# One decode step of a hybrid recurrent model with gated linear attention

A Trainium2 kernel in Tile, and a series of changes to it. Each change is traced through the code, then its result is given.

The kernel carries 512 prompt tokens and 8 sample tokens (`N` = 520) through two layers. `project` streams each weight group by DMA into a `raw` tile, splits it into a high and a low F32R part (`whi`, `wlo`, two slots per tag, one unit ahead), and accumulates three matmul products per K tile in a PSUM tile that an evacuation function reads. `tick` weaves side generators such as `pair_core` between the matmuls, and waits between engines follow from the recorded tile accesses. `phase` and `fn` add order-only edges that keep each `fn` activation behind the load of its table set and ahead of the next load. In the default mode, layer 1 always runs as `layer1(True)`; when `flag` is 0, a `tc.If` block reloads `h` from `h_d`, normalises it again and runs `layer1(False)`.

## The inputs

The reference program's inputs, by name, type and shape:

~~~text
x_prompt: float32 [1, 512, 1024]
x_sample: float32 [8, 1, 1024]
p_prompt: float32 [2, 1, 512, 256]
p_sample: float32 [2, 8, 1, 256]
state_a_h: float32 [1, 8, 1024]
state_a_conv: float32 [1, 8, 3, 1024]
state_b_ssm: float32 [1, 8, 16, 64, 128]
state_b_conv: float32 [1, 8, 3, 1536]
state_c: float32 [1, 8, 16, 128, 128]
norm_w: float32 [2, 1024]
norm_f: float32 [1024]
ab_w_in: float32 [1, 1024, 4624]
a_conv_w: float32 [1, 4, 1024]
a_conv_b: float32 [1, 1024]
a_w_r: float32 [1, 8, 128, 128]
a_b_r: float32 [1, 1024]
a_w_i: float32 [1, 8, 128, 128]
a_b_i: float32 [1, 1024]
a_lam: float32 [1, 1024]
b_conv_w: float32 [1, 4, 1536]
b_conv_b: float32 [1, 1536]
b_dt_bias: float32 [1, 16]
b_a_log: float32 [1, 16]
b_d: float32 [1, 16]
b_norm_w: float32 [1, 1024]
ab_w_out: float32 [1, 2048, 1024]
c_w_in: float32 [1, 1024, 8192]
c_lb: float32 [2, 2048]
c_norm_w: float32 [1, 2048]
c_w_out: float32 [1, 2048, 1024]
ple_proj: float32 [2, 256, 1024]
ple_gate: float32 [2, 1024, 1024]
~~~

## The kernel

This version passes the check below. Parts that the changes do not touch are left out, as marked.

~~~python
import math
from collections import deque
from contextlib import ExitStack
import concourse.bass as bass
import concourse.tile as tile
from concourse import mybir
from concourse.masks import make_identity
from concourse._compat import with_exitstack
F32 = mybir.dt.float32
F32R = mybir.dt.float32r
U32 = mybir.dt.uint32
I32 = mybir.dt.int32
AF = mybir.ActivationFunctionType
ALU = mybir.AluOpType
AX = mybir.AxisListType
PSUM = bass.MemoryType.PSUM
DRAM = bass.MemoryType.DRAM
MUL, ADD, SUB, MAX, MIN = ALU.mult, ALU.add, ALU.subtract, ALU.max, ALU.min
T = 512
NS = 8
N = T + NS
HN = N // 2
D = 1024
KT = D // 128
NH = 16
CH = 128
NCH = T // CH
EPS = 1e-6
LN2 = math.log(2.0)
LB_FAST = math.exp(-1.1)
SPLIT_AHEAD, EVAC_AHEAD = 400, 200
LEV = [64, 32, 16, 8, 4, 2, 1]
SETS = {"E": "exp_and_others", "L": "natural_log", "S": "sigmoid_and_others", "Q": "sqrt_and_others",
        "U": "silu_and_others"}
@with_exitstack
def hybrid_decode_step_kernel(ctx: ExitStack, tc: tile.TileContext, I, O, mode="both"):
    nc = tc.nc
    act, dve, pool, pe, sp = nc.scalar, nc.vector, nc.gpsimd, nc.tensor, nc.sync
    cst = ctx.enter_context(tc.tile_pool(name="cst", bufs=1))
    wp = ctx.enter_context(tc.tile_pool(name="wp", bufs=2))
    big = ctx.enter_context(tc.tile_pool(name="big", bufs=1))
    psm = ctx.enter_context(tc.tile_pool(name="psm", bufs=2, space=PSUM))
    psa = ctx.enter_context(tc.tile_pool(name="psa", bufs=4, space=PSUM))
    drp = ctx.enter_context(tc.tile_pool(name="drp", bufs=1, space=DRAM))
    def ctile(shape, name, dt=F32):
        return cst.tile(shape, dt, tag=name, name=name)
    def mmps(name):
        return psm.tile([128, 2, 512], F32, tag="mm", name=name)
    def axps(name):
        return psa.tile([128, 512], F32, tag="ax", name=name)
    def halves(ap):
        return ap.rearrange("p (a b) -> p a b", a=2)
    def ps520(ps):
        return ps[:, :, :HN]
    def bc(ap, shape):
        return ap.to_broadcast(shape)
    def tt(out, a, b, op):
        dve.tensor_tensor(out=out, in0=a, in1=b, op=op)
    def stt(out, a, s, b, op0, op1):
        dve.scalar_tensor_tensor(out=out, in0=a, scalar=s, in1=b, op0=op0, op1=op1)
    def ts(out, a, s1, op0, s2=None, op1=None, eng=None):
        eng = eng or dve
        if op1 is None:
            eng.tensor_scalar(out=out, in0=a, scalar1=s1, scalar2=None, op0=op0)
        else:
            eng.tensor_scalar(out=out, in0=a, scalar1=s1, scalar2=s2, op0=op0, op1=op1)
    ph = {"head": None, "ops": []}
    NOSYNC = mybir.DependencyInfo(mybir.DependencyClass.NoSync, mybir.DependencyReason.DATA)
    def phase(s):
        inst = act.preload_act_table_set(SETS[s]).ins
        for o in ph["ops"]:
            tc.add_manual_dep(inst, o.name, NOSYNC, reason="table set")
        ph["head"], ph["ops"] = inst, [inst]
    def phase_reset():
        ph["head"], ph["ops"] = None, []
    def fn(out, in_, func, **kw):
        inst = act.activation(out, in_, func, **kw).ins
        tc.add_manual_dep(inst, ph["head"].name, NOSYNC, reason="table set")
        ph["ops"].append(inst)
    l0 = tc.tile_pool(name="l0", bufs=1)
    lp = l0.__enter__()
    def slot(tag, name, shape=None, dt=F32):
        return lp.tile(shape or [128, KT, N], dt, tag=tag, name=name)
    def ltile(shape, name, dt=F32):
        return lp.tile(shape, dt, tag=name, name=name)
    groups, units = [], []
    def add_weights(ap, k0, kk, c0, ncols, uc):
        for c in range(c0, c0 + ncols, 2 * uc):
            g = len(groups)
            w = min(2 * uc, c0 + ncols - c)
            groups.append((ap, k0, kk, c, w))
            for s in range(0, w, uc):
                units.append((g, s, uc, kk))
    raw_of, split_of = {}, {}
    state = {"g": 0}
    def load_group():
        g = state["g"]
        if g >= len(groups):
            return
        state["g"] += 1
        ap, k0, kk, c, w = groups[g]
        r = wp.tile([128, 2048], F32, tag="raw", name=f"wraw{g}")
        v = r[:, :kk * w].rearrange("p (k c) -> p k c", k=kk)
        sp.dma_start(out=v, in_=ap[k0 * 128:(k0 + kk) * 128, c:c + w].rearrange("(k p) c -> p k c", p=128))
        raw_of[g] = v
    def split_unit(u):
        if u >= len(units) or u in split_of:
            return
        g, s, uc, kk = units[u]
        while state["g"] <= min(g + 1, len(groups) - 1):
            load_group()
        v = raw_of[g][:, :, s:s + uc]
        hi = wp.tile([128, 1024], F32R, tag="whi", name=f"whi{u}")
        lo = wp.tile([128, 1024], F32R, tag="wlo", name=f"wlo{u}")
        hv = hi[:, :kk * uc].rearrange("p (k c) -> p k c", k=kk)
        lv = lo[:, :kk * uc].rearrange("p (k c) -> p k c", k=kk)
        with tc.high_priority(offset=SPLIT_AHEAD):
            act.copy(hv, v)
            tt(lv, v, hv.bitcast(F32), SUB)
        split_of[u] = (hv, lv)
    w_in0, w_out0 = I["ab_w_in"][0], I["ab_w_out"][0]
    w_in1, w_out1 = I["c_w_in"][0], I["c_w_out"][0]
    sec = {}
    def section(name, *a):
        sec[name] = len(units)
        add_weights(*a)
    section("proj0", I["ple_proj"][0], 0, 2, 0, 1024, 512)
    section("ax", w_in0, 0, 8, 0, 1024, 128)
# ... lines 129 to 137 left out
        section(f"f{pr}", w_in1, 0, 8, 2048 + c, 256, 128)
        section(f"g{pr}", w_in1, 0, 8, 6144 + c, 256, 128)
        section(f"v{pr}", w_in1, 0, 8, 4096 + c, 256, 128)
        section(f"q{pr}", w_in1, 0, 8, c, 256, 128)
        if pr in (2, 4, 6):
            section(f"o{pr}", w_out1, 4 * (pr // 2 - 1), 4, 0, 1024, 256)
    section("o7", w_out1, 12, 2, 0, 1024, 512)
    section("o8", w_out1, 14, 2, 0, 1024, 512)
    section("pg1", I["ple_gate"][1], 0, 8, 0, 1024, 128)
    side = deque()
    credit = [0.0]
    rate = [1.0]
    def tick(n=1.0):
        credit[0] += n * rate[0]
        while credit[0] >= 1.0:
            credit[0] -= 1.0
            while side:
                try:
                    next(side[0])
                    break
                except StopIteration:
                    side.popleft()
    def drain():
        credit[0] = 0.0
        while side:
            try:
                next(side[0])
            except StopIteration:
                side.popleft()
    def project(u, m, pair, kmap, evac, name):
        split_unit(u)
        if m == 0:
            split_unit(u + 1)
        hw, lw = split_of[u]
        xh, xl = pair
        ps = mmps(name)
        nk = len(kmap)
        c = slice(m * 128, (m + 1) * 128)
        for k in range(nk):
            for i, (w, x) in enumerate(((hw, xh), (hw, xl), (lw, xh))):
                for h in range(2):
                    pe.matmul(ps[:, h, :HN], lhsT=w[:, k, c], rhs=x[:, kmap[k], h * HN:(h + 1) * HN],
                              start=(k == 0 and i == 0), stop=(k == nk - 1 and i == 2))
            tick()
        with tc.high_priority(offset=EVAC_AHEAD):
            evac(ps)
    K8 = list(range(8))
    def load_pk(tag, layer):
        pk = slot(tag, f"pk{layer}", [128, 4160])
        sp.dma_start(out=pk[:, :1024].rearrange("p (i d) -> p i d", i=4),
                     in_=I["p_prompt"][layer, 0].rearrange("(i p) d -> p i d", p=128))
        sp.dma_start(out=pk[:NS, 1024:1280], in_=I["p_sample"][layer].rearrange("b o d -> (b o) d"))
        return pk
    def split_pk(pk, tag, layer):
        pp = slot(tag, f"pp{layer}", [128, 4, N], F32R)
        for k in range(2):
            ps = mmps(f"pT{layer}{k}")
            for i in range(4):
                pe.transpose(ps[:, 0, i * 128:(i + 1) * 128], pk[:, i * 256 + k * 128:i * 256 + (k + 1) * 128], ident)
            pe.transpose(ps[:, 1, :NS], pk[:NS, 1024 + k * 128:1024 + (k + 1) * 128], ident[:NS, :NS])
            for s, d in ((ps[:, 0, :], slice(0, T)), (ps[:, 1, :NS], slice(T, N))):
                act.copy(pp[:, k, d], s)
                tt(pp[:, 2 + k, d], s, pp[:, k, d].bitcast(F32), SUB)
        return pp[:, :2], pp[:, 2:]
    x_p, x_s = I["x_prompt"], I["x_sample"]
    pk0 = load_pk("bx", 0)
    load_group()
    xt = slot("z", "xt", [128, 4, D])
    for i in range(4):
        sp.dma_start(out=xt[:, i, :], in_=x_p[0, i * 128:(i + 1) * 128, :])
    htmp = big.tile([128, 4160], F32, tag="h", name="htmp")
    xs8 = htmp[:NS, :D]
    sp.dma_start(out=xs8, in_=x_s.rearrange("b o d -> (b o) d"))
    NR1, NR2 = 124, 80
    prow = ltile([128, 2, 128], "prow")
    def rows(j, r0, ap):
        act.dma_start(out=prow[r0:r0 + ap.shape[0], j, :], in_=ap)
    rows(1, 0, I["norm_w"].rearrange("l (t p) -> (l t) p", p=128))
    rows(1, 16, I["norm_f"].rearrange("(t p) -> t p", p=128))
# ... lines 217 to 225 left out
    rows(0, 112, I["b_conv_b"].rearrange("o (t p) -> (o t) p", p=128))
    ident = ctile([128, 128], "ident")
    make_identity(nc, ident)
    cc = ctile([128, 8], "cc")
    pool.memset(cc[:, 0:1], 2.0 ** -116)
    tiny = cc[:, 0:1]
    nhalf = ctile([128, 16], "nhalf")
    pool.memset(nhalf, -0.5)
    ones = ctile([128, 128], "ones")
    pool.memset(ones, 1.0)
    def select(t, pattern, base, cm, fill):
        pool.affine_select(out=t, in_=t, pattern=pattern, compare_op=ALU.is_ge, fill=fill, base=base,
                           channel_multiplier=cm)
    pt = ctile([128, 2, 128], "pt")
    def params(j, nr):
        ps = axps(f"pt{j}")
        pe.transpose(ps[:, :nr], prow[:nr, j, :], ident[:nr, :nr])
        dve.tensor_copy(pt[:, j, :nr], ps[:, :nr])
    def P1(r, n=1):
        return pt[:, 0, r:r + n]
    def P2(r, n=1):
        return pt[:, 1, r:r + n]
    def rsqrt_mean(dst, src, n, width):
        ts(dst, src, 1.0 / n, MUL, EPS, ADD)
        pool.tensor_tensor(out=dst, in0=dst, in1=nhalf[:, :width], op=ALU.pow)
    pl_d = [drp.tile([128, KT, N], F32, tag=f"pl{i}", name=f"pl{i}_d") for i in range(2)]
    def embed(layer, pk, pptag, sttag):
        PP = split_pk(pk, pptag, layer)
        stg = slot(sttag, f"plt{layer}")
        def mk(j):
            def f(ps):
                act.copy(halves(stg[:, j]), ps520(ps))
                if j % 4 == 3:
                    pool.dma_start(out=pl_d[layer][:, j - 3:j + 1], in_=stg[:, j - 3:j + 1])
            return f
        for j in range(8):
            project(sec[f"proj{layer}"] + j // 4, j % 4, PP, [0, 1], mk(j), f"pl{layer}{j}")
# ... lines 263 to 271 left out
    xnh = big.tile([128, KT, N], F32R, tag="p0", name="xnh")
    xnl = big.tile([128, KT, N], F32R, tag="p1", name="xnl")
# ... lines 274 to 289 left out
    XN = (xnh, xnl)
# ... lines 291 to 295 left out
    BC = bcs[:, :4 * N].rearrange("p (t n) -> p t n", t=4)
    btok = bcs[:, 4 * N:4 * N + 1024].rearrange("p (c g n) -> p c g n", c=4, g=2)
    RW = T + 3 + NS
# ... lines 299 to 301 left out
    LC = ltile([128, 20, 11], "LC")
# ... lines 303 to 306 left out
    SC = htmp[:, 1024:1504].rearrange("p (t b k) -> p t b k", t=20, b=NS)
# ... lines 308 to 319 left out
    act.dma_start(out=dtw, in_=w_in0[:, 4608:4624].rearrange("(k p) c -> p k c", p=128))
    act.copy(dtwh, dtw)
    tt(dtwl, dtw, dtwh.bitcast(F32), SUB)
    hb = ltile([128, 3, NH], "hb")
    act.dma_start(out=hb[:, 0, :], in_=I["b_dt_bias"][0].partition_broadcast(128))
    act.dma_start(out=hb[:, 1, :], in_=I["b_a_log"][0].partition_broadcast(128))
# ... lines 326 to 335 left out
    def log1p_of(z, n, name):
        t = ltile([128, 4, n], name)
        s, s2, q, r = t[:, 0], t[:, 1], t[:, 2], t[:, 3]
        ts(s, z, 2.0, ADD)
        dve.reciprocal(q, s)
        tt(s, z, q, MUL)
        tt(s2, s, s, MUL)
        ts(q, s2, 1.0 / 17.0, MUL)
        for c in (15, 13, 11, 9, 7, 5, 3):
            stt(q, q, 1.0 / c, s2, ADD, MUL)
        stt(r, q, 1.0, s, ADD, MUL)
        ts(r, r, 2.0, MUL)
        return r
    def accurate_exp(t, k):
        fn(t, t, AF.Exp, scale=1.0 / (1 << k))
        for _ in range(k):
            tt(t, t, t, MUL)
    phase("E")
    lamt = ltile([128, 3, 8], "lamt")
    act.activation(lamt[:, 0], P1(56, 8), AF.Abs)
    ts(lamt[:, 0], lamt[:, 0], -1.0, MUL)
    accurate_exp(lamt[:, 0], 5)
    l1p_ = log1p_of(lamt[:, 0], 8, "lam_s")
    ts(lamt[:, 1], P1(56, 8), -1.0, MUL, 0.0, MAX)
    tt(lamt[:, 1], lamt[:, 1], l1p_, ADD)
    ts(lamt[:, 2], lamt[:, 1], 8.0, MUL)
    ts(lamt[:, 1], lamt[:, 1], -8.0, MUL)
    c8 = [lamt[:, 1, j:j + 1] for j in range(8)]
    nc8 = [lamt[:, 2, j:j + 1] for j in range(8)]
    aneg = hb[:, 2, :]
    dve.tensor_copy(aneg, hb[:, 1, :])
    accurate_exp(aneg, 5)
    ts(aneg, aneg, -1.0, MUL)
    lbt = ctile([128, 10, NH], "lbt")
    mx, e0, e1, sm, lb, omlb, lb60, oml60, lbf, omf = (lbt[:, i] for i in range(10))
    tt(mx, P2(32, 16), P2(48, 16), MAX)
    tt(e0, P2(32, 16), mx, SUB)
    tt(e1, P2(48, 16), mx, SUB)
    accurate_exp(lbt[:, 1:3], 5)
    tt(sm, e0, e1, ADD)
    dve.reciprocal(sm, sm)
    tt(lb, e1, sm, MUL)
    tt(omlb, e0, sm, MUL)
    ts(lb60, lb, 2.0 ** 60, MUL, 2.0 ** -60, MAX)
    ts(oml60, omlb, 2.0 ** 60, MUL)
    flag = ctile([1, 1], "flag", I32)
    fl = ctile([128, 4], "fl")
    dve.tensor_reduce(out=fl[:, 0:1], in_=lb, axis=AX.X, op=MIN)
    psf = axps("flag")
    pe.transpose(psf[:1, :128], fl[:, 0:1], ident)
    dve.tensor_reduce(out=fl[:1, 1:2], in_=psf[:1, :128], axis=AX.X, op=MIN)
    ts(fl[:1, 2:3], fl[:1, 1:2], LB_FAST, ALU.is_ge)
    dve.tensor_copy(flag, fl[:1, 2:3])
    pe.matmul(psf[:, 128:129], lhsT=ones[:1, :], rhs=fl[:1, 2:3], start=True, stop=True)
    ts(fl[:, 3:4], psf[:, 128:129], -0.6, MUL, 0.6, ADD)
    ts(lbf, lb, fl[:, 3:4], MAX)
    ts(fl[:, 2:3], fl[:, 3:4], -1.0, MUL, 1.0, ADD)
    ts(omf, omlb, fl[:, 2:3], MIN)
    def conv(raw, dst, w3, w2, w1, w0, b):
        act.activation(dst, raw[:, 3:3 + T], AF.Identity, scale=w3, bias=b)
        for s, w in ((2, w2), (1, w1), (0, w0)):
            stt(dst, raw[:, s:s + T], w, dst, MUL, ADD)
    def evac_raw(ps, i, lc):
        raw = raws[i % 2]
        act.copy(halves(raw[:, 3:3 + N]), ps520(ps))
        pool.tensor_copy(LC[:, lc, :], raw[:, T:T + 11])
        return raw
    xa = slot("xa", "xa")
    lr = slot("w", "lr")
    lg = slot("acy", "lg")
    lt = slot("z", "lt")
    def gates(j):
        for w, dst, b in ((wr, lr, 40), (wi, lg, 48)):
            ps = mmps(f"g{j}{b}")
            for h in range(2):
                pe.matmul(ps[:, h, :HN], lhsT=w[:, j, :], rhs=xa[:, j, h * HN:(h + 1) * HN], start=True, stop=True)
            fn(halves(dst[:, j]), ps520(ps), AF.Sigmoid, bias=P1(b + j))
            yield
        fn(lt[:, j], lr[:, j], AF.Tanh, scale=nc8[j])
        tt(lg[:, j], lg[:, j], xa[:, j], MUL)
        yield
    def evac_ax(j):
        def f(ps):
            raw = evac_raw(ps, j, j)
            conv(raw, xa[:, j, :T], P1(24 + j), P1(16 + j), P1(8 + j), P1(j), P1(32 + j))
            s = xa[:, j, T:]
            ts(s, LC[:, j, 3:], P1(24 + j), MUL, P1(32 + j), ADD)
            for k in (2, 1, 0):
                stt(s, SC[:, j, :, k], P1(8 * k + j), s, MUL, ADD)
            side.append(gates(j))
        return f
    phase("S")
    rate[0] = 0.5
    for j in range(8):
        project(sec["ax"] + j, 0, XN, K8, evac_ax(j), f"ax{j}")
    ahs = ltile([128, 8, 9], "ahs")
    def lru():
        phase("E")
        for j in range(8):
            fn(lr[:, j], lr[:, j], AF.Exp, scale=c8[j])
            vtmp = cst.tile([128, N], F32, tag="sgt", name=f"vtmp{j}", bufs=2)
            act.activation(vtmp, lr[:, j], AF.Square)
            stt(lt[:, j], vtmp, 1.0, lt[:, j], ADD, MUL)
            yield
        phase("Q")
# ... lines 441 to 450 left out
        aho = cst.tile([16, D], F32, tag="misc", name="aho")
# ... lines 452 to 460 left out
    def silu_xbc(j):
        dst = bx[:, j, :T] if j < 8 else BC[:, j - 8, :T]
        fn(dst, dst, AF.Silu)
        yield
    def evac_xbc(j):
        def f(ps):
            raw = evac_raw(ps, j, 8 + j)
            dst = bx[:, j, :T] if j < 8 else BC[:, j - 8, :T]
            conv(raw, dst, P1(100 + j), P1(88 + j), P1(76 + j), P1(64 + j), P1(112 + j))
            side.append(silu_xbc(j))
        return f
# ... lines 472 to 484 left out
    def wb(k):
        return bc(P1(64 + 12 * k, 12).unsqueeze(2), [128, 12, NS])
# ... lines 487 to 500 left out
    acsT_d = drp.tile([64, 128], F32, tag="acsT", name="acsT_d")
    sb_d = drp.tile([32, 128], F32, tag="sbd", name="sb_d")
# ... lines 503 to 512 left out
    def h64(ap, n=8):
        return ap.rearrange("p (h d) -> p h d", h=n)
    def load_acs(c):
        pool.dma_start(out=abc, in_=acsT_d[c * 16:(c + 1) * 16, :].partition_broadcast(128))
    def ssd_start():
# ... lines 518 to 547 left out
        spread = cst.tile([16, D], F32, tag="misc", name="spread")
# ... lines 549 to 621 left out
    def ssd_end():
        for hf in range(2):
            pst = axps(f"sp{hf}")
            for j in range(4):
                f = hf * 4 + j
                pe.transpose(pst[:, j * 128:(j + 1) * 128], S0[:, f * 128:(f + 1) * 128], ident)
            act.copy(xdt[:, hf * 512:(hf + 1) * 512], pst)
            yield
        pool.dma_start(out=O["bs_p"].rearrange("o b (j e) p n -> (e p) (o b j) n", e=2),
                       in_=xdt.rearrange("p (j n) -> p j n", j=8))
    agr = big.tile([128, KT, N], F32, tag="h", name="agr")
    zs = slot("z", "zs")
    def evac_copy(dst):
        def mk(j):
            def f(ps):
                act.copy(halves(dst[:, j]), ps520(ps))
            return f
        return mk
    def silu_gate(t):
        phase("U")
        for j in range(0, 8, 2):
            fn(t[:, j:j + 2], t[:, j:j + 2], AF.Silu)
            yield
    def ssd_a():
        yield from ssd_start()
        yield from ssd_chunk(0)
        yield from ssd_chunk(1)
    def ssd_b():
        yield from silu_gate(agr)
        phase("E")
        yield from ssd_chunk(2)
        for j in range(4):
            tt(xa[:, j], xa[:, j], agr[:, j], MUL)
        yield from ssd_chunk(3)
        for j in range(4, 8):
            tt(xa[:, j], xa[:, j], agr[:, j], MUL)
        yield from ssd_end()
# ... lines 659 to 669 left out
    aoh = big.tile([128, KT, N], F32R, tag="p0", name="aoh")
    aol = big.tile([128, KT, N], F32R, tag="p1", name="aol")
# ... lines 672 to 716 left out
    def row_rstd(dst, acc, n, name):
        ps = axps(name)
        for i in range(5):
            t0 = i * 128 if i < 4 else N - 128
            pe.matmul(ps[:, i:i + 1], lhsT=acc[:, t0:t0 + 128], rhs=ones[:, 0:1], start=True, stop=True)
        r = cst.tile([128, 8], F32, tag="rr", name="r" + name)
        rsqrt_mean(r[:, :5], ps[:, :5], n, 5)
        dg = sqt.rearrange("p a n -> p (a n)")[:, :640].rearrange("p (i n) -> p i n", i=5)
        tt(dg, bc(ident.unsqueeze(1), [128, 5, 128]), bc(r[:, :5].unsqueeze(2), [128, 5, 128]), MUL)
        ps = mmps(name + "b")
        for i in range(4):
            pe.matmul(ps[:, 0, i * 128:(i + 1) * 128], lhsT=ones, rhs=dg[:, i], start=True, stop=True)
        pe.matmul(ps[:, 1, :NS], lhsT=ones, rhs=dg[:, 4, 120:], start=True, stop=True)
        act.copy(dst[:, :T], ps[:, 0, :])
        act.copy(dst[:, T:], ps[:, 1, :NS])
# ... lines 732 to 750 left out
    def b_pairs():
        boh = slot("w", "boh", dt=F32R)
        bol = slot("acy", "bol", dt=F32R)
        boh_.extend((boh, bol))
        for f in range(8):
            act.copy(boh[:, f], bx[:, f])
            tt(bol[:, f], bx[:, f], boh[:, f].bitcast(F32), SUB)
            yield
    def ssd_rest():
        d = {}
        yield from silu_gate(zs)
        yield from ssd_sample(range(4), d)
        yield from b_out(0)
        yield from ssd_sample(range(4, 8), d)
        yield from b_out(1)
        yield from b_pairs()
    h = big.tile([128, KT, N], F32, tag="h", name="h")
# ... lines 768 to 773 left out
    def add_x():
# ... lines 775 to 777 left out
        xq = cst.tile([16, D], F32, tag="misc", name="xq")
# ... lines 779 to 792 left out
    def add_split(hh, hl):
        def mk(j):
            def f(ps):
                tt(halves(h[:, j]), halves(h[:, j]), ps520(ps), ADD)
                act.copy(hh[:, j], h[:, j])
                tt(hl[:, j], h[:, j], hh[:, j].bitcast(F32), SUB)
            return f
        return mk
    for _ in add_x():
        pass
    pl0 = slot("z", "pl0")
    sp.dma_start(out=pl0, in_=pl_d[0])
    ev = add_split(hph, hpl)
    for j in range(8):
        project(sec["out0b"] + j, 0, tuple(boh_), K8, ev(j), f"ob{j}")
    acy2 = load_pk("acy", 1)
    def conv_states():
        cvo = acy2[:, 1280:3840]
        for q in range(5):
            ps = axps(f"lc{q}")
            for i in range(4):
                pe.transpose(ps[:11, i * 128:(i + 1) * 128], LC[:, q * 4 + i, :], ident)
            dve.tensor_copy(cvo[:11, q * 512:(q + 1) * 512], ps[:11, :])
            yield
        for nm, a, w, src in (("ac", 0, 1024, "state_a_conv"), ("bc", 1024, 1536, "state_b_conv")):
            pool.dma_start(out=O[nm + "_p"][0, 0], in_=cvo[0:3, a:a + w])
            pool.dma_start(out=O[nm + "_s"][0][:, 2, :], in_=cvo[3:11, a:a + w])
            pool.dma_start(out=O[nm + "_s"][0][:, 0:2, :], in_=I[src][0][:, 1:3, :])
    def evac_pg(pl, after):
        def mk(j):
            def f(ps):
                sg = cst.tile([128, N], F32, tag="sgt", name=f"sgt{j}", bufs=2)
                fn(halves(sg), ps520(ps), AF.Sigmoid)
                tt(sg, sg, pl[:, j], MUL)
                tt(h[:, j], h[:, j], sg, ADD)
                after(j)
            return f
        return mk
    def sq_acc(j):
        if j == 0:
            act.activation(acc1, h[:, j], AF.Square)
        else:
            act.activation(sqt[:, j % 2], h[:, j], AF.Square)
            tt(acc1, acc1, sqt[:, j % 2], ADD)
    phase("S")
    side.append(conv_states())
    rate[0] = 0.2
    ev = evac_pg(pl0, sq_acc)
    for j in range(8):
        project(sec["pg0"] + j, 0, (hph, hpl), K8, ev(j), f"pg0{j}")
    drain()
    embed(1, acy2, "xa", "w")
    xh1 = big.tile([128, KT, N], F32R, tag="p0", name="xh1")
    xl1 = big.tile([128, KT, N], F32R, tag="p1", name="xl1")
    XN = (xh1, xl1)
    h_d = drp.tile([128, KT, N], F32, tag="h_d", name="h_d")
    if mode == "both":
        pool.dma_start(out=h_d, in_=h)
    def norm1(name):
        row_rstd(acc1, acc1, D, name)
        for j in range(8):
            t = sqt[:, j % 2]
            stt(t, h[:, j], P2(8 + j), acc1, MUL, MUL)
            act.copy(xh1[:, j], t)
            tt(xl1[:, j], t, xh1[:, j].bitcast(F32), SUB)
    norm1("n1")
    l0.__exit__(None, None, None)
    vsd = drp.tile([NH, NS, 128], F32, tag="vsd", name="vsd")
    st_in, st_out = I["state_c"][0], O["c_s"][0]
    def c4(ap):
        return ap.rearrange("p (c t) -> p c t", c=NCH)
    def layer1(fast):
        l1 = tc.tile_pool(name="l1f" if fast else "l1g", bufs=2)
        l1p = l1.__enter__()
        def row(tag, name, bufs=2, n=N, dt=F32):
            return l1p.tile([128, n], dt, tag=tag, name=name, bufs=bufs)
        oh = l1p.tile([128, 4, N], F32R, tag="oh", name="oh", bufs=1)
        ol = l1p.tile([128, 4, N], F32R, tag="ol", name="ol", bufs=1)
        smask = l1p.tile([128, NCH, CH], F32, tag="smask", name="smask", bufs=1)
        pool.memset(smask, 1.0)
        pool.memset(smask[:, :, 0:1], 0.0)
        NA = 2 if fast else 1
        ats = [row(f"at{i}", f"ats{i}", bufs=1, n=T) for i in range(NA)]
        for a in ats:
            pool.memset(a, 0.0)
        if fast:
            amask = l1p.tile([128, CH], F32, tag="amask", name="amask", bufs=1)
            pool.memset(amask, 1.0)
            select(amask, [[1, CH]], 0, -1, 0.0)
        else:
            amasks = l1p.tile([128, len(LEV), 64], F32, tag="amasks", name="amasks", bufs=1)
# ... lines 884 to 889 left out
        H = {}
        def evac_f(hd):
            def f(ps):
                d = H[hd] = {}
                d["g"] = row("g", f"g{hd}", 4)
                d["k"] = row("k", f"k{hd}", 4)
                fn(halves(d["g"]), ps520(ps), AF.Sigmoid)
                fn(halves(d["k"]), ps520(ps), AF.Sigmoid, scale=-1.0)
                ts(d["k"], d["k"], omlb[:, hd:hd + 1], MUL)
                d["fs"] = l1p.tile([128, NS], F32, tag="fs", name=f"fs{hd}", bufs=4)
                ts(d["fs"], d["g"][:, T:], omlb[:, hd:hd + 1], MUL, lb[:, hd:hd + 1], ADD)
            return f
        def evac_g(hd):
            def f(ps):
                sg = H[hd]["sg"] = row("sg", f"sg{hd}", 4)
                fn(halves(sg), ps520(ps), AF.Sigmoid)
                stt(halves(sg), halves(sg), P2(64 + hd), ps520(ps), MUL, MUL)
            return f
        def evac_v(hd):
            def f(ps):
                v = row("v", f"v{hd}", 1)
                act.copy(halves(v), ps520(ps))
                pv = axps(f"vt{hd}")
                for c in range(NCH):
                    pe.transpose(pv[:, c * 128:(c + 1) * 128], v[:, c * 128:(c + 1) * 128], ident)
                vt = H[hd]["vt"] = row("vt", f"vtok{hd}", 4, T)
                act.copy(vt, pv)
                ps2 = axps(f"vs{hd}")
                pe.transpose(ps2[:NS, :128], v[:, T:], ident)
                vs = l1p.tile([NS, 128], F32, tag="vs", name=f"vs{hd}", bufs=2)
                dve.tensor_copy(vs, ps2[:NS, :128])
                pool.dma_start(out=vsd[hd], in_=vs)
            return f
        def evac_q(hd):
            def f(ps):
                q = H[hd]["q"] = row("q", f"q{hd}", 4)
                act.activation(halves(q), ps520(ps), AF.Copy, scale=128.0 ** -0.5)
            return f
        def decay(hd, d):
            g = d["g"][:, :T]
            if fast:
                fn(g, g, AF.Ln, scale=omf[:, hd:hd + 1], bias=lbf[:, hd:hd + 1])
            else:
                fn(g, g, AF.Ln, scale=oml60[:, hd:hd + 1], bias=lb60[:, hd:hd + 1])
                ts(g, g, -60.0 * LN2, ADD)
            dve.tensor_tensor_scan(out=g, data0=smask.rearrange("p c t -> p (c t)"), data1=g, initial=0.0,
                                   op0=MUL, op1=ADD)
            d["b"] = g
        def head(hd):
            d = H[hd]
            q, k, vt, sg, b = d["q"], d["k"], d["vt"], d["sg"], d["b"]
            st = l1p.tile([128, NS, 128], F32, tag="st", name=f"st{hd}", bufs=2)
            sp.dma_start(out=st, in_=st_in[:, hd].rearrange("b k v -> k b v"))
            vb = l1p.tile([128, NS, 128], F32, tag="vb", name=f"vb{hd}", bufs=1)
            pool.dma_start(out=vb, in_=vsd[hd].partition_broadcast(128))
            at = ats[hd % NA]
            at4 = c4(at)
            sc = l1p.tile([128, 3, NCH], F32, tag="sc", name=f"sc{hd}", bufs=2)
            b4 = c4(b)
            nb_ = 2 if fast else 1
            kd = row("kd", f"kd{hd}", nb_, T)
            qe = row("qe", f"qe{hd}", nb_, T)
            last = b4[:, :, CH - 1:CH]
            if fast:
                mid = b4[:, :, CH // 2 - 1:CH // 2]
                tt(c4(kd), b4, bc(mid, [128, NCH, CH]), SUB)
                dve.tensor_copy(sc[:, 0].unsqueeze(2), last)
                dve.tensor_copy(sc[:, 1].unsqueeze(2), mid)
                tt(sc[:, 2].unsqueeze(2), last, mid, SUB)
                fn(qe, kd, AF.Exp)
                fn(kd, kd, AF.Exp, scale=-1.0)
                fn(sc, sc, AF.Exp)
                yield
                tt(qe, qe, q[:, :T], MUL)
# ... lines 964 to 966 left out
                for c in range(NCH):
                    cs = slice(c * CH, (c + 1) * CH)
                    pe.matmul(pa[:, cs], lhsT=kd[:, cs], rhs=qe[:, cs], start=True, stop=True)
                dve.copy_predicated(at4, bc(amask.bitcast(U32).unsqueeze(1), [128, NCH, CH]), c4(pa))
                yield
            else:
                dd = row("dd", f"dd{hd}", 1, T)
                pa = axps(f"A{hd}")
                for c in range(NCH):
                    cs = slice(c * CH, (c + 1) * CH)
                    pe.matmul(pa[:, cs], lhsT=k[:, cs], rhs=q[:, cs], start=True, stop=True)
                dve.copy_predicated(at4, bc(ident.bitcast(U32).unsqueeze(1), [128, NCH, CH]), c4(pa))
                yield
# ... lines 980 to 1017 left out
            S = row("S", f"S{hd}", nb_, T)
# ... lines 1019 to 1040 left out
            ms = l1p.tile([128, 12], F32, tag="ms", name=f"ms{hd}", bufs=2)
# ... lines 1042 to 1055 left out
            os_ = l1p.tile([128, 2, NS], F32, tag="os", name=f"os{hd}", bufs=2)
# ... lines 1057 to 1071 left out
            tt(og[:, T:], os_[:, 0], sg[:, T:], MUL)
            act.copy(oh[:, hd % 4], og)
            tt(ol[:, hd % 4], og, oh[:, hd % 4].bitcast(F32), SUB)
            yield
        def pair_core(pr):
# ... lines 1077 to 1081 left out
            yield
            if not fast:
                yield from head(a)
                yield from head(b_)
                return
            gs = [head(a), head(b_)]
            while gs:
                for g in list(gs):
                    try:
# ... lines 1091 to 1094 left out
        def add_to_h(j):
            def f(ps):
                tt(halves(h[:, j]), halves(h[:, j]), ps520(ps), ADD)
            return f
        for pr in range(8):
# ... lines 1100 to 1102 left out
            for nm, ev in (("f", evac_f), ("g", evac_g)):
                for i, hd in enumerate((a, b_)):
                    project(sec[f"{nm}{pr}"] + i, 0, XN, K8, ev(hd), f"{nm}{hd}")
            rate[0] = 1.0
            if pr:
                side.append(pair_core(pr - 1))
            for nm, ev in (("v", evac_v), ("q", evac_q)):
                for i, hd in enumerate((a, b_)):
                    project(sec[f"{nm}{pr}"] + i, 0, XN, K8, ev(hd), f"{nm}{hd}")
            drain()
            if pr in (2, 4, 6):
                for j in range(8):
                    project(sec[f"o{pr}"] + j // 2, j % 2, (oh, ol), [0, 1, 2, 3], add_to_h(j), f"o{pr}_{j}")
        side.append(pair_core(7))
        for j in range(8):
            project(sec["o7"] + j // 4, j % 4, (oh, ol), [0, 1], add_to_h(j), f"o7_{j}")
        drain()
        h1h, h1l = XN
        ev = add_split(h1h, h1l)
        for j in range(8):
            project(sec["o8"] + j // 4, j % 4, (oh, ol), [2, 3], ev(j), f"o8_{j}")
        l1.__exit__(None, None, None)
        l2 = tc.tile_pool(name="l2f" if fast else "l2g", bufs=1)
        l2p = l2.__enter__()
        pl1 = l2p.tile([128, KT, N], F32, tag="pl1", name="pl1")
        sp.dma_start(out=pl1, in_=pl_d[1])
        ytk = l2p.tile([128, 5, D], F32, tag="ytk", name="ytk")
        psr = axps("ssf")
        def final(j):
            sq = sqt[:, j % 2]
            act.activation(sq, h[:, j], AF.Square)
            for i in range(5):
                n = 128 if i < 4 else NS
                pe.matmul(psr[:n, i * 8 + j:i * 8 + j + 1], lhsT=sq[:, i * 128:i * 128 + n], rhs=ones[:, 0:1],
                          start=True, stop=True)
            ts(h[:, j], h[:, j], P2(16 + j), MUL)
            pt_ = axps(f"ft{j}")
            for i in range(4):
                pe.transpose(pt_[:, i * 128:(i + 1) * 128], h[:, j, i * 128:(i + 1) * 128], ident)
            act.copy(ytk[:, 0:4, j * 128:(j + 1) * 128], pt_.rearrange("p (i d) -> p i d", i=4))
            pt2 = axps(f"fs{j}")
            pe.transpose(pt2[:NS, :128], h[:, j, T:], ident)
# ... lines 1145 to 1147 left out
        for j in range(8):
            project(sec["pg1"] + j, 0, (h1h, h1l), K8, ev(j), f"pg1{j}")
        dve.memset(ss, 1.0)
        dve.tensor_reduce(out=ss[:, 0:4], in_=psr[:, :32].rearrange("p (i j) -> p i j", i=4), axis=AX.X, op=ADD)
        dve.tensor_reduce(out=ss[:NS, 4:5], in_=psr[:NS, 32:40], axis=AX.X, op=ADD)
        rsqrt_mean(ss[:, :5], ss[:, :5], D, 5)
        for i in range(4):
            if i % 2:
                act.activation(ytk[:, i], ytk[:, i], AF.Copy, scale=ss[:, i:i + 1])
            else:
                ts(ytk[:, i], ytk[:, i], ss[:, i:i + 1], MUL)
            sp.dma_start(out=O["y_p"][0, i * 128:(i + 1) * 128, :], in_=ytk[:, i])
        ts(ytk[:NS, 4], ytk[:NS, 4], ss[:NS, 4:5], MUL)
        sp.dma_start(out=O["y_s"].rearrange("b o d -> (b o) d"), in_=ytk[:NS, 4])
        l2.__exit__(None, None, None)
    if mode != "robust":
        layer1(True)
    if mode == "robust":
        layer1(False)
    elif mode == "both":
        rv = nc.values_load(flag, min_val=0, max_val=1)
        with tc.If(rv == 0):
            phase_reset()
            raw_of.clear()
            split_of.clear()
            state["g"] = units[sec["f0"]][0]
            sp.dma_start(out=h, in_=h_d)
            for j in range(8):
                sq_acc(j)
            norm1("n2")
            layer1(False)
_INS = ["x_prompt", "x_sample", "p_prompt", "p_sample", "state_a_h", "state_a_conv", "state_b_ssm", "state_b_conv",
        "state_c", "norm_w", "norm_f", "ab_w_in", "a_conv_w", "a_conv_b", "a_w_r", "a_b_r", "a_w_i", "a_b_i", "a_lam",
        "b_conv_w", "b_conv_b", "b_dt_bias", "b_a_log", "b_d", "b_norm_w", "ab_w_out", "c_w_in", "c_lb", "c_norm_w",
        "c_w_out", "ple_proj", "ple_gate"]
_OUTS = [("y_p", (1, 512, 1024)), ("y_s", (8, 1, 1024)), ("ah_p", (1, 1, 1024)), ("ac_p", (1, 1, 3, 1024)),
         ("bs_p", (1, 1, 16, 64, 128)), ("bc_p", (1, 1, 3, 1536)), ("c_p", (1, 1, 16, 128, 128)), ("ah_s", (1, 8, 1024)),
         ("ac_s", (1, 8, 3, 1024)), ("bs_s", (1, 8, 16, 64, 128)), ("bc_s", (1, 8, 3, 1536)),
         ("c_s", (1, 8, 16, 128, 128))]
def kernel(**inputs):
    import numpy as _np
    import concourse.bacc as _bacc
    from concourse.bass_utils import run_bass_kernel_spmd as _run
    nc = _bacc.Bacc("TRN2", target_bir_lowering=False, num_devices=1)
    arrays, ins, outs = {}, {}, {}
    for name in _INS:
        a = _np.ascontiguousarray(inputs[name])
        arrays[f"in_{name}_dram"] = a
        ins[name] = nc.dram_tensor(f"in_{name}_dram", a.shape, mybir.dt.from_np(a.dtype), kind="ExternalInput").ap()
    for i, (name, shape) in enumerate(_OUTS):
        outs[name] = nc.dram_tensor(f"out_{i}_dram", shape, F32, kind="ExternalOutput").ap()
    with tile.TileContext(nc, schedule_with_timeline_sim=True) as tc:
        hybrid_decode_step_kernel(tc, ins, outs)
    r = _run(nc, [arrays], core_ids=[0])
    return tuple(r.results[0][f"out_{i}_dram"] for i in range(len(_OUTS)))
~~~

## The check

Each version is built for the chip and then run in the instruction-level simulator with its race detector on. The run must end, and the outputs must be finite and agree with the reference within bounds. A version can fail by a data race (a PSUM bank conflict among them), a semaphore race, a deadlock, NaN or inf, wrong values, a read of memory that it has not written, or a refusal by the build. The simulator fills memory that was never written with NaN and refuses most reads of bytes that still belong to an earlier tile. Tile gives a tile its slot at its first write; tiles of one tag take their slots in the order in which the code first writes them, while other ready work may be reordered; a deadlock over slots is found when the kernel is built.

## Change 1, to the kernel above

~~~diff
--- before.py
+++ after.py
@@ -28,7 +28,6 @@
 EPS = 1e-6
 LN2 = math.log(2.0)
 LB_FAST = math.exp(-1.1)
-SPLIT_AHEAD, EVAC_AHEAD = 400, 200
 LEV = [64, 32, 16, 8, 4, 2, 1]
 SETS = {"E": "exp_and_others", "L": "natural_log", "S": "sigmoid_and_others", "Q": "sqrt_and_others",
         "U": "silu_and_others"}
@@ -114,9 +113,8 @@
         lo = wp.tile([128, 1024], F32R, tag="wlo", name=f"wlo{u}")
         hv = hi[:, :kk * uc].rearrange("p (k c) -> p k c", k=kk)
         lv = lo[:, :kk * uc].rearrange("p (k c) -> p k c", k=kk)
-        with tc.high_priority(offset=SPLIT_AHEAD):
-            act.copy(hv, v)
-            tt(lv, v, hv.bitcast(F32), SUB)
+        act.copy(hv, v)
+        tt(lv, v, hv.bitcast(F32), SUB)
         split_of[u] = (hv, lv)
     w_in0, w_out0 = I["ab_w_in"][0], I["ab_w_out"][0]
     w_in1, w_out1 = I["c_w_in"][0], I["c_w_out"][0]
@@ -179,8 +177,7 @@
                     pe.matmul(ps[:, h, :HN], lhsT=w[:, k, c], rhs=x[:, kmap[k], h * HN:(h + 1) * HN],
                               start=(k == 0 and i == 0), stop=(k == nk - 1 and i == 2))
             tick()
-        with tc.high_priority(offset=EVAC_AHEAD):
-            evac(ps)
+        evac(ps)
     K8 = list(range(8))
     def load_pk(tag, layer):
         pk = slot(tag, f"pk{layer}", [128, 4160])
@@ -366,8 +363,8 @@
     dve.tensor_copy(aneg, hb[:, 1, :])
     accurate_exp(aneg, 5)
     ts(aneg, aneg, -1.0, MUL)
-    lbt = ctile([128, 10, NH], "lbt")
-    mx, e0, e1, sm, lb, omlb, lb60, oml60, lbf, omf = (lbt[:, i] for i in range(10))
+    lbt = ctile([128, 8, NH], "lbt")
+    mx, e0, e1, sm, lb, omlb, lb60, oml60 = (lbt[:, i] for i in range(8))
     tt(mx, P2(32, 16), P2(48, 16), MAX)
     tt(e0, P2(32, 16), mx, SUB)
     tt(e1, P2(48, 16), mx, SUB)
@@ -386,11 +383,6 @@
     dve.tensor_reduce(out=fl[:1, 1:2], in_=psf[:1, :128], axis=AX.X, op=MIN)
     ts(fl[:1, 2:3], fl[:1, 1:2], LB_FAST, ALU.is_ge)
     dve.tensor_copy(flag, fl[:1, 2:3])
-    pe.matmul(psf[:, 128:129], lhsT=ones[:1, :], rhs=fl[:1, 2:3], start=True, stop=True)
-    ts(fl[:, 3:4], psf[:, 128:129], -0.6, MUL, 0.6, ADD)
-    ts(lbf, lb, fl[:, 3:4], MAX)
-    ts(fl[:, 2:3], fl[:, 3:4], -1.0, MUL, 1.0, ADD)
-    ts(omf, omlb, fl[:, 2:3], MIN)
     def conv(raw, dst, w3, w2, w1, w0, b):
         act.activation(dst, raw[:, 3:3 + T], AF.Identity, scale=w3, bias=b)
         for s, w in ((2, w2), (1, w1), (0, w0)):
@@ -845,23 +837,19 @@
     xh1 = big.tile([128, KT, N], F32R, tag="p0", name="xh1")
     xl1 = big.tile([128, KT, N], F32R, tag="p1", name="xl1")
     XN = (xh1, xl1)
-    h_d = drp.tile([128, KT, N], F32, tag="h_d", name="h_d")
-    if mode == "both":
-        pool.dma_start(out=h_d, in_=h)
-    def norm1(name):
-        row_rstd(acc1, acc1, D, name)
-        for j in range(8):
-            t = sqt[:, j % 2]
-            stt(t, h[:, j], P2(8 + j), acc1, MUL, MUL)
-            act.copy(xh1[:, j], t)
-            tt(xl1[:, j], t, xh1[:, j].bitcast(F32), SUB)
-    norm1("n1")
+    row_rstd(acc1, acc1, D, "n1")
+    for j in range(8):
+        t = sqt[:, j % 2]
+        stt(t, h[:, j], P2(8 + j), acc1, MUL, MUL)
+        act.copy(xh1[:, j], t)
+        tt(xl1[:, j], t, xh1[:, j].bitcast(F32), SUB)
     l0.__exit__(None, None, None)
     vsd = drp.tile([NH, NS, 128], F32, tag="vsd", name="vsd")
     st_in, st_out = I["state_c"][0], O["c_s"][0]
     def c4(ap):
         return ap.rearrange("p (c t) -> p c t", c=NCH)
     def layer1(fast):
+        phase_reset()
         l1 = tc.tile_pool(name="l1f" if fast else "l1g", bufs=2)
         l1p = l1.__enter__()
         def row(tag, name, bufs=2, n=N, dt=F32):
@@ -928,7 +916,7 @@
         def decay(hd, d):
             g = d["g"][:, :T]
             if fast:
-                fn(g, g, AF.Ln, scale=omf[:, hd:hd + 1], bias=lbf[:, hd:hd + 1])
+                fn(g, g, AF.Ln, scale=omlb[:, hd:hd + 1], bias=lb[:, hd:hd + 1])
             else:
                 fn(g, g, AF.Ln, scale=oml60[:, hd:hd + 1], bias=lb60[:, hd:hd + 1])
                 ts(g, g, -60.0 * LN2, ADD)
@@ -1117,7 +1105,8 @@
         for j in range(8):
             project(sec["o7"] + j // 4, j % 4, (oh, ol), [0, 1], add_to_h(j), f"o7_{j}")
         drain()
-        h1h, h1l = XN
+        h1h = big.tile([128, KT, N], F32R, tag="p0", name="h1h")
+        h1l = big.tile([128, KT, N], F32R, tag="p1", name="h1l")
         ev = add_split(h1h, h1l)
         for j in range(8):
             project(sec["o8"] + j // 4, j % 4, (oh, ol), [2, 3], ev(j), f"o8_{j}")
@@ -1160,22 +1149,20 @@
         ts(ytk[:NS, 4], ytk[:NS, 4], ss[:NS, 4:5], MUL)
         sp.dma_start(out=O["y_s"].rearrange("b o d -> (b o) d"), in_=ytk[:NS, 4])
         l2.__exit__(None, None, None)
-    if mode != "robust":
-        layer1(True)
-    if mode == "robust":
-        layer1(False)
-    elif mode == "both":
+    if mode == "both":
+        split_unit(sec["f0"])
+        split_unit(sec["f0"] + 1)
         rv = nc.values_load(flag, min_val=0, max_val=1)
-        with tc.If(rv == 0):
-            phase_reset()
-            raw_of.clear()
-            split_of.clear()
-            state["g"] = units[sec["f0"]][0]
-            sp.dma_start(out=h, in_=h_d)
-            for j in range(8):
-                sq_acc(j)
-            norm1("n2")
+        saved = (dict(raw_of), dict(split_of), dict(state))
+        with tc.If(rv == 1) as cmp:
+            layer1(True)
+        for cur, old in zip((raw_of, split_of, state), saved):
+            cur.clear()
+            cur.update(old)
+        with cmp.Else():
             layer1(False)
+    else:
+        layer1(mode == "fast")
 _INS = ["x_prompt", "x_sample", "p_prompt", "p_sample", "state_a_h", "state_a_conv", "state_b_ssm", "state_b_conv",
         "state_c", "norm_w", "norm_f", "ab_w_in", "a_conv_w", "a_conv_b", "a_w_r", "a_b_r", "a_w_i", "a_b_i", "a_lam",
         "b_conv_w", "b_conv_b", "b_dt_bias", "b_a_log", "b_d", "b_norm_w", "ab_w_out", "c_w_in", "c_lb", "c_norm_w",
@@ -1196,7 +1183,7 @@
         ins[name] = nc.dram_tensor(f"in_{name}_dram", a.shape, mybir.dt.from_np(a.dtype), kind="ExternalInput").ap()
     for i, (name, shape) in enumerate(_OUTS):
         outs[name] = nc.dram_tensor(f"out_{i}_dram", shape, F32, kind="ExternalOutput").ap()
-    with tile.TileContext(nc, schedule_with_timeline_sim=True) as tc:
+    with tile.TileContext(nc) as tc:
         hybrid_decode_step_kernel(tc, ins, outs)
     r = _run(nc, [arrays], core_ids=[0])
     return tuple(r.results[0][f"out_{i}_dram"] for i in range(len(_OUTS)))
~~~

The change runs the two `layer1` versions as `tc.If` and `Else` branches, splits the first `f0` units beforehand, allocates `h1h` and `h1l` anew, and drops the priorities, the `lbf`/`omf` clamps and the timeline option. Two things are to be checked: whether the `wp` tiles in the restored `split_of` and `raw_of` are still held when `Else` reads them, and whether `xh1` and `xl1` still own `p0` and `p1` there.

The `f0` section has 256 columns and `uc` = 128, so it makes two units, and both are in `split_of` before the branches. The restore puts both entries back, and `project` in `Else` reads the same tiles as `lhsT`. They do keep their slots until then, and tags `whi` and `wlo` have 2 slots each.

In the `If` branch, `project(sec["f0"] + 1, ...)` has `m` = 0 and calls `split_unit` for the first `g0` unit. Its `act.copy(hv, v)` needs a third `whi`. That waits for a release that can come only after the reads in `Else`, `Else` comes after the `If` branch, and the `If` branch cannot finish without `g0`: a closed circle. The `g0` and `v0` groups then sit unsplit in both `raw` slots, so the next load stops too.

The second place is also faulty. `Else` still reads `xh1`, so `p0`, with one slot, is not free for the `h1h` written in `If`. That write comes at `o8`, after all eight pairs, whereas the third `whi` is requested in the second projection.

Verdict: it deadlocks.

Result: the version deadlocked.

~~~text
DeadlockException: Deadlock detected!
Tile whi66_5439 (needed by I-5441, InstTensorCopy from kernel.py::116) is waiting for a slot of tag 'whi' of pool 'wp' (bufs=2); all of that tag's slots are held by whi64_5239, whi65_5346.
Tile wraw35_5555 (needed by I-5556, InstDMACopy from kernel.py::103) is waiting for a slot of tag 'raw' of pool 'wp' (bufs=2); all of that tag's slots are held by wraw33_5237, wraw34_5437.
Tile st2_6820 (needed by I-6821, InstDMACopy from kernel.py::930) is waiting for a slot of tag 'st' of pool 'l1f' (bufs=2); all of that tag's slots are held by st0_6121, st1_6141.
If the tiles on a line above must be live at the same time, raise bufs= for their tag or give some of them another tag.
  line 1186, in kernel: with tile.TileContext(nc) as tc:
~~~

## Change 2, to the kernel above

~~~diff
--- before.py
+++ after.py
@@ -1160,22 +1160,20 @@
         ts(ytk[:NS, 4], ytk[:NS, 4], ss[:NS, 4:5], MUL)
         sp.dma_start(out=O["y_s"].rearrange("b o d -> (b o) d"), in_=ytk[:NS, 4])
         l2.__exit__(None, None, None)
-    if mode != "robust":
-        layer1(True)
-    if mode == "robust":
-        layer1(False)
-    elif mode == "both":
+    if mode == "both":
+        split_unit(sec["f0"])
+        split_unit(sec["f0"] + 1)
         rv = nc.values_load(flag, min_val=0, max_val=1)
-        with tc.If(rv == 0):
-            phase_reset()
-            raw_of.clear()
-            split_of.clear()
-            state["g"] = units[sec["f0"]][0]
-            sp.dma_start(out=h, in_=h_d)
-            for j in range(8):
-                sq_acc(j)
-            norm1("n2")
+        saved = (dict(raw_of), dict(split_of), dict(state))
+        with tc.If(rv == 1) as cmp:
+            layer1(True)
+        for cur, old in zip((raw_of, split_of, state), saved):
+            cur.clear()
+            cur.update(old)
+        with cmp.Else():
             layer1(False)
+    else:
+        layer1(mode == "fast")
 _INS = ["x_prompt", "x_sample", "p_prompt", "p_sample", "state_a_h", "state_a_conv", "state_b_ssm", "state_b_conv",
         "state_c", "norm_w", "norm_f", "ab_w_in", "a_conv_w", "a_conv_b", "a_w_r", "a_b_r", "a_w_i", "a_b_i", "a_lam",
         "b_conv_w", "b_conv_b", "b_dt_bias", "b_a_log", "b_d", "b_norm_w", "ab_w_out", "c_w_in", "c_lb", "c_norm_w",
@@ -1196,7 +1194,7 @@
         ins[name] = nc.dram_tensor(f"in_{name}_dram", a.shape, mybir.dt.from_np(a.dtype), kind="ExternalInput").ap()
     for i, (name, shape) in enumerate(_OUTS):
         outs[name] = nc.dram_tensor(f"out_{i}_dram", shape, F32, kind="ExternalOutput").ap()
-    with tile.TileContext(nc, schedule_with_timeline_sim=True) as tc:
+    with tile.TileContext(nc) as tc:
         hybrid_decode_step_kernel(tc, ins, outs)
     r = _run(nc, [arrays], core_ids=[0])
     return tuple(r.results[0][f"out_{i}_dram"] for i in range(len(_OUTS)))
~~~

The change replaces the fast pass and conditional rerun with `tc.If` and `Else` branches, splits two `f0` units beforehand, restores the weight bookkeeping between branches and drops the timeline option. Two things are to be checked: whether the `phase` dependencies built from `ph["ops"]` stay within one branch's block, and whether the `wp` tiles named by the restored `split_of` and `raw_of` still hold their slots in `Else`.

`fn` ends with `ph["ops"].append(inst)`, and `layer1(True)` reaches it from `evac_f`, `evac_g`, `decay`, `head` and `evac_pg`. When the `If` block closes, the list names activations of that block. The restore loop covers `raw_of`, `split_of` and `state`, not `ph`, and the diff deletes the `phase_reset()` that stood in the conditional. `layer1` must call `phase` before its first `fn`, since in the kernel above `layer1(False)` runs after `phase_reset()` and `fn` reads `ph["head"].name`. The first `phase` in `Else` runs `for o in ph["ops"]` and gives its table load an edge to those activations.

`If` and `Else` form one conditional, scheduled as a discrete unit. The load inside it waits for instructions that are issued only as part of that unit. The unit waits for itself and never becomes ready, with no slot involved, so scheduling stops at the exit of the context.

The `wp` place holds a second fault. Both `f0` units are read again in `Else` and keep both `whi` slots, while the `If` branch needs a third for `g0`. That request lies inside the conditional, which is never entered, so the edge is met first.

Verdict: it deadlocks.

Result: the version deadlocked.

~~~text
DeadlockException: Deadlock detected!
  line 1197, in kernel: with tile.TileContext(nc) as tc:
~~~

## Change 3, to the kernel above

~~~diff
--- before.py
+++ after.py
@@ -77,10 +77,11 @@
         inst = act.activation(out, in_, func, **kw).ins
         tc.add_manual_dep(inst, ph["head"].name, NOSYNC, reason="table set")
         ph["ops"].append(inst)
+    wsp = ctx.enter_context(tc.tile_pool(name="wsp", bufs=1))
     l0 = tc.tile_pool(name="l0", bufs=1)
     lp = l0.__enter__()
     def slot(tag, name, shape=None, dt=F32):
-        return lp.tile(shape or [128, KT, N], dt, tag=tag, name=name)
+        return (wsp if tag == "w" else lp).tile(shape or [128, KT, N], dt, tag=tag, name=name)
     def ltile(shape, name, dt=F32):
         return lp.tile(shape, dt, tag=name, name=name)
     groups, units = [], []
@@ -92,10 +93,10 @@
             for s in range(0, w, uc):
                 units.append((g, s, uc, kk))
     raw_of, split_of = {}, {}
-    state = {"g": 0}
+    state = {"g": 0, "end": 0}
     def load_group():
         g = state["g"]
-        if g >= len(groups):
+        if g >= state["end"]:
             return
         state["g"] += 1
         ap, k0, kk, c, w = groups[g]
@@ -103,15 +104,18 @@
         v = r[:, :kk * w].rearrange("p (k c) -> p k c", k=kk)
         sp.dma_start(out=v, in_=ap[k0 * 128:(k0 + kk) * 128, c:c + w].rearrange("(k p) c -> p k c", p=128))
         raw_of[g] = v
-    def split_unit(u):
+    def split_unit(u, dst=None):
         if u >= len(units) or u in split_of:
             return
         g, s, uc, kk = units[u]
-        while state["g"] <= min(g + 1, len(groups) - 1):
+        while state["g"] <= min(g + 1, state["end"] - 1):
             load_group()
         v = raw_of[g][:, :, s:s + uc]
-        hi = wp.tile([128, 1024], F32R, tag="whi", name=f"whi{u}")
-        lo = wp.tile([128, 1024], F32R, tag="wlo", name=f"wlo{u}")
+        if dst:
+            hi, lo = dst
+        else:
+            hi = wp.tile([128, 1024], F32R, tag="whi", name=f"whi{u}")
+            lo = wp.tile([128, 1024], F32R, tag="wlo", name=f"wlo{u}")
         hv = hi[:, :kk * uc].rearrange("p (k c) -> p k c", k=kk)
         lv = lo[:, :kk * uc].rearrange("p (k c) -> p k c", k=kk)
         with tc.high_priority(offset=SPLIT_AHEAD):
@@ -144,6 +148,7 @@
     section("o7", w_out1, 12, 2, 0, 1024, 512)
     section("o8", w_out1, 14, 2, 0, 1024, 512)
     section("pg1", I["ple_gate"][1], 0, 8, 0, 1024, 128)
+    state["end"] = units[sec["f0"]][0] + 1
     side = deque()
     credit = [0.0]
     rate = [1.0]
@@ -841,33 +846,32 @@
     for j in range(8):
         project(sec["pg0"] + j, 0, (hph, hpl), K8, ev(j), f"pg0{j}")
     drain()
-    embed(1, acy2, "xa", "w")
+    embed(1, acy2, "xa", "bx")
     xh1 = big.tile([128, KT, N], F32R, tag="p0", name="xh1")
     xl1 = big.tile([128, KT, N], F32R, tag="p1", name="xl1")
     XN = (xh1, xl1)
-    h_d = drp.tile([128, KT, N], F32, tag="h_d", name="h_d")
-    if mode == "both":
-        pool.dma_start(out=h_d, in_=h)
-    def norm1(name):
-        row_rstd(acc1, acc1, D, name)
-        for j in range(8):
-            t = sqt[:, j % 2]
-            stt(t, h[:, j], P2(8 + j), acc1, MUL, MUL)
-            act.copy(xh1[:, j], t)
-            tt(xl1[:, j], t, xh1[:, j].bitcast(F32), SUB)
-    norm1("n1")
+    row_rstd(acc1, acc1, D, "n1")
+    for j in range(8):
+        t = sqt[:, j % 2]
+        stt(t, h[:, j], P2(8 + j), acc1, MUL, MUL)
+        act.copy(xh1[:, j], t)
+        tt(xl1[:, j], t, xh1[:, j].bitcast(F32), SUB)
+    first = slot("w", "first", [128, 4160], F32R)
+    for i in range(2):
+        split_unit(sec["f0"] + i, [first[:, (2 * i + e) * 1024:(2 * i + e + 1) * 1024] for e in range(2)])
     l0.__exit__(None, None, None)
     vsd = drp.tile([NH, NS, 128], F32, tag="vsd", name="vsd")
     st_in, st_out = I["state_c"][0], O["c_s"][0]
     def c4(ap):
         return ap.rearrange("p (c t) -> p c t", c=NCH)
     def layer1(fast):
+        phase_reset()
         l1 = tc.tile_pool(name="l1f" if fast else "l1g", bufs=2)
         l1p = l1.__enter__()
         def row(tag, name, bufs=2, n=N, dt=F32):
             return l1p.tile([128, n], dt, tag=tag, name=name, bufs=bufs)
-        oh = l1p.tile([128, 4, N], F32R, tag="oh", name="oh", bufs=1)
-        ol = l1p.tile([128, 4, N], F32R, tag="ol", name="ol", bufs=1)
+        oh, ol = (first[:, e * 4 * N:(e + 1) * 4 * N].rearrange("p (k n) -> p k n", k=4) for e in range(2))
+        load_group()
         smask = l1p.tile([128, NCH, CH], F32, tag="smask", name="smask", bufs=1)
         pool.memset(smask, 1.0)
         pool.memset(smask[:, :, 0:1], 0.0)
@@ -928,7 +932,7 @@
         def decay(hd, d):
             g = d["g"][:, :T]
             if fast:
-                fn(g, g, AF.Ln, scale=omf[:, hd:hd + 1], bias=lbf[:, hd:hd + 1])
+                fn(g, g, AF.Ln, scale=omlb[:, hd:hd + 1], bias=lb[:, hd:hd + 1])
             else:
                 fn(g, g, AF.Ln, scale=oml60[:, hd:hd + 1], bias=lb60[:, hd:hd + 1])
                 ts(g, g, -60.0 * LN2, ADD)
@@ -1160,22 +1164,19 @@
         ts(ytk[:NS, 4], ytk[:NS, 4], ss[:NS, 4:5], MUL)
         sp.dma_start(out=O["y_s"].rearrange("b o d -> (b o) d"), in_=ytk[:NS, 4])
         l2.__exit__(None, None, None)
-    if mode != "robust":
-        layer1(True)
-    if mode == "robust":
-        layer1(False)
-    elif mode == "both":
+    state["end"] = len(groups)
+    if mode == "both":
         rv = nc.values_load(flag, min_val=0, max_val=1)
-        with tc.If(rv == 0):
-            phase_reset()
-            raw_of.clear()
-            split_of.clear()
-            state["g"] = units[sec["f0"]][0]
-            sp.dma_start(out=h, in_=h_d)
-            for j in range(8):
-                sq_acc(j)
-            norm1("n2")
+        saved = (dict(raw_of), dict(split_of), dict(state))
+        with tc.If(rv == 1) as cmp:
+            layer1(True)
+        for cur, old in zip((raw_of, split_of, state), saved):
+            cur.clear()
+            cur.update(old)
+        with cmp.Else():
             layer1(False)
+    else:
+        layer1(mode == "fast")
 _INS = ["x_prompt", "x_sample", "p_prompt", "p_sample", "state_a_h", "state_a_conv", "state_b_ssm", "state_b_conv",
         "state_c", "norm_w", "norm_f", "ab_w_in", "a_conv_w", "a_conv_b", "a_w_r", "a_b_r", "a_w_i", "a_b_i", "a_lam",
         "b_conv_w", "b_conv_b", "b_dt_bias", "b_a_log", "b_d", "b_norm_w", "ab_w_out", "c_w_in", "c_lb", "c_norm_w",
@@ -1196,7 +1197,7 @@
         ins[name] = nc.dram_tensor(f"in_{name}_dram", a.shape, mybir.dt.from_np(a.dtype), kind="ExternalInput").ap()
     for i, (name, shape) in enumerate(_OUTS):
         outs[name] = nc.dram_tensor(f"out_{i}_dram", shape, F32, kind="ExternalOutput").ap()
-    with tile.TileContext(nc, schedule_with_timeline_sim=True) as tc:
+    with tile.TileContext(nc) as tc:
         hybrid_decode_step_kernel(tc, ins, outs)
     r = _run(nc, [arrays], core_ids=[0])
     return tuple(r.results[0][f"out_{i}_dram"] for i in range(len(_OUTS)))
~~~

The change runs the `layer1` versions as `tc.If` and `Else` branches, places the first `f0` weights in `first`, shares that tile with `oh` and `ol`, and bounds early loads with `state["end"]`. Two things are to be checked: whether each branch finishes reading the weights in `first` before writing `oh` or `ol`, and whether every `wp` tile that `Else` reads still holds its slot there.

The `dst` pieces of `first` lie in columns 0 to 4095; `oh` is columns 0 to 2079 and `ol` 2080 to 4159. In each branch the `f0` projections come at `pr` = 0, while `head` writes `oh` and `ol` from the `pair_core(pr - 1)` appended at `pr` = 1. Those writes overlap bytes that the earlier matmuls read, so they wait for them. `Else` runs only when `If` did not, and finds the weights, `h` and `xh1` untouched.

Before the branches, lookahead can put only one `f0` unit into `wp`: `split_unit(u + 1)` from the unit before `f0`, after which the `dst` call returns. That tile keeps one of two `whi` slots through `If`. The other slot rotates, because one unit's matmuls never need the next unit's tile. `state["end"]` stops loading after the `f0` group, whose splits all precede the branches, so no `raw` tile is carried and each branch loads `g0` itself.

`phase_reset()` opens `layer1`, so the first `phase` in a branch names nothing from outside it. `decay` may read `omlb` and `lb` directly, because its fast form now executes only when `flag` is 1, where `lbf` and `omf` equal `lb` and `omlb`.

Verdict: it passes the check.

Result: the version passed the check.
